# A change to a kernel

A Trainium2 kernel in raw Bass for eight cores. Each change is traced through the code before it is run; then its result is given, and at the end why.

## The inputs

From the reference program:

~~~python
D_MODEL = 2048
BATCH = 8
SEQ = 2048
DEPTH = 1
DEC_BATCH = 128
DEC_SEQ = 8
D_CONV = D_MODEL // 2
CONV_W = 3
HEAD_DIM = 64
D_ATTN = D_MODEL // 2
N_HEADS = D_ATTN // HEAD_DIM
N_KV_HEADS = N_HEADS // 4
GROUP = N_HEADS // N_KV_HEADS
D_KV = N_KV_HEADS * HEAD_DIM
WINDOW = 128
BLOCK = WINDOW
LN_EPS = 1e-5
ALPHA = (2 * DEPTH) ** 0.25
BETA = (8 * DEPTH) ** -0.25
NEG = -1e30
SPLIT_SIZES = (D_CONV, D_CONV, D_CONV, D_CONV, D_ATTN, D_KV, D_KV, D_ATTN, D_MODEL, D_MODEL)
D_IN_TOTAL = sum(SPLIT_SIZES)
SPLIT_OFFSETS = tuple(int(o) for o in np.cumsum(SPLIT_SIZES)[:-1])
def setup_inputs(seed: int = 0) -> dict:
    key = jax.random.key(seed)
    ks = jax.random.split(key, 16)
    f32 = jnp.float32
    col_scale = jnp.asarray(np.concatenate([
        np.full(D_CONV, 1.0), np.full(D_CONV, 1.0), np.full(D_CONV, BETA), np.full(D_CONV, 1.0),
        np.full(D_ATTN, 1.0), np.full(D_KV, 1.0), np.full(D_KV, BETA), np.full(D_ATTN, 1.0),
        np.full(D_MODEL, 1.0), np.full(D_MODEL, 1.0)]).astype(np.float32))
    x_prompt = jax.random.normal(ks[0], (BATCH, SEQ, D_MODEL), f32)
    x_sample = jax.random.normal(ks[1], (DEC_BATCH, DEC_SEQ, D_MODEL), f32)
    cache_k = jax.random.normal(ks[2], (DEPTH, DEC_BATCH, WINDOW, N_KV_HEADS, HEAD_DIM), f32)
    cache_v = jax.random.normal(ks[3], (DEPTH, DEC_BATCH, WINDOW, N_KV_HEADS, HEAD_DIM), f32) * BETA
    state_conv = jax.random.normal(ks[4], (DEPTH, DEC_BATCH, CONV_W - 1, D_CONV), f32) * BETA
    w_in = jax.random.normal(ks[5], (DEPTH, D_MODEL, D_IN_TOTAL), f32) * (D_MODEL ** -0.5) * col_scale
    conv_w = jax.random.normal(ks[6], (DEPTH, CONV_W, D_CONV), f32) * (CONV_W ** -0.5)
    attn_sinks = jax.random.normal(ks[7], (DEPTH, N_HEADS), f32) * 0.5
    w_conv_out = jax.random.normal(ks[8], (DEPTH, D_CONV, D_MODEL), f32) * (D_CONV ** -0.5) * BETA
    w_attn_out = jax.random.normal(ks[9], (DEPTH, D_ATTN, D_MODEL), f32) * (D_ATTN ** -0.5) * BETA
    w_out = jax.random.normal(ks[10], (DEPTH, D_MODEL, D_MODEL), f32) * (D_MODEL ** -0.5) * BETA
    ln_g = 1.0 + 0.02 * jax.random.normal(ks[11], (DEPTH, D_MODEL), f32)
    ln_b = 0.02 * jax.random.normal(ks[12], (DEPTH, D_MODEL), f32)
    return {"x_prompt": x_prompt, "x_sample": x_sample, "cache_k": cache_k, "cache_v": cache_v,
            "state_conv": state_conv, "w_in": w_in, "conv_w": conv_w, "attn_sinks": attn_sinks,
            "w_conv_out": w_conv_out, "w_attn_out": w_attn_out, "w_out": w_out,
            "ln_g": ln_g, "ln_b": ln_b}
~~~

## The kernel

This version passes the check below. Parts that the changes do not touch are left out, as marked.

~~~python
import numpy as np
from contextlib import ExitStack
import concourse.bass as bass
import concourse.mybir as mybir
from concourse.bass_utils import run_bass_kernel_spmd
F32, BF16 = mybir.dt.float32, mybir.dt.bfloat16
AF = mybir.ActivationFunctionType
ALU = mybir.AluOpType
D = 2048; DC = 1024; NH = 16; NKV = 4; HD = 64; WIN = 128
NCORES = 8; SEQ = 2048; NSEQ = 16; DS = 8
NTOK = SEQ + NSEQ * DS
ALPHA2 = 2.0 * float(2.0 ** 0.25)
LN_EPS4 = 4e-5
NEGBIG = -1e30
CUTS = [(0, 512), (512, 512), (1024, 512), (1536, 384), (1920, 256)]
NCUT = 5
TILES_OF = [range(0, 4), range(4, 8), range(8, 12), range(12, 15), range(15, 17)]
CUT_OF = [t // 4 if t < 12 else 3 if t < 15 else 4 for t in range(17)]
SLOPES = [2.0 ** (-8.0 * (h + 1) / NH) for h in range(NH)]
NRING = 8
HALVES = [(0, 1), (2, 3, 4)]
UNITS = [(0, j, rp) for j in range(2) for rp in range(2)] + [(16, j, sp) for j in range(2) for sp in range(2)] + \
        [(t, j, rp) for t in range(1, 16) for j in range(2) for rp in range(2)]
def head(j, half, r):
    return 4 * (2 * j + half) + r
GROUP = [("k", 0, 1), ("k", 1, 1), ("q", 0, 1), ("q", 1, 1)]
def work_order():
    w = [("setup",)]
    w += [("k", 0, 0), ("k", 1, 0), ("q", 0, 0), ("q", 1, 0), ("group",)] + GROUP
    w += [("q", b, n) for b in range(2, 8) for n in range(2)]
    w += [("v", t) for n in range(2) for t in TILES_OF[n]]
    for n in range(2, NCUT):
        w += [("k", j, n) for j in range(2)]
        w += [("v", t) for t in TILES_OF[n]]
        w += [("q", b, n) for b in range(8)]
    w += [("qs", j) for j in range(2)]
    nu, g = len(UNITS), 0
    def unit(k):
        return UNITS[k] if 0 <= k < nu else None
    for c in range(8):
        for n in range(NCUT):
            for part in range(4):
                w += [("c", c, n, part)]
                if part == 0:
                    w += [("cg", c, n)]
                if part == 1:
                    w += [("cu", c, n)]
                if part == 3:
                    w += [("ce", c, n)]
                k = g // 2
                if g % 2 == 0:
                    w += [("n", unit(k - 1)), ("pt", unit(k - 1))] if unit(k - 1) else []
                    w += [("s", unit(k))] if unit(k) else []
                    w += [("pv", unit(k - 3))] if unit(k - 3) else []
                g += 1
    assert (g // 2) - 3 >= nu
    w += [("z", b, n) for b in range(8) for n in range(NCUT)]
    w += [("d", e, n) for half in HALVES for e in range(16) for n in half]
    w += [("e", t, nb) for t in range(8) for nb in range(2)]
    prev = None
    for t in range(17):
        for nb in range(2 if t < 8 else 0, 4):
            w += [("e", t, nb)]
            if nb == (2 if t < 8 else 0) and prev is not None:
                w += [("lb", prev)]
        w += [("la", t)]
        prev = t
    w += [("last", q) for q in range(4)]
    return w
def ordinals(work):
    n, out = {}, {}
    for it in work:
        n[it[0]] = n.get(it[0], 0) + 1
        out[it] = n[it[0]]
    return out
def build_nc():
    nc = bass.Bass("TRN2", target_bir_lowering=False, dynamic_dma_scratch_size=8192)
    def din(name, shape):
        return nc.dram_tensor(name, list(shape), F32, kind="ExternalInput").ap()
    def dout(name, shape):
        return nc.dram_tensor(name, list(shape), F32, kind="ExternalOutput").ap()
    x_d = din("x", [NTOK, D])
# ... lines 83 to 97 left out
    ss_d = din("nslope", [128, 4])
    y_d = dout("y", [NTOK, D])
    ko_d = dout("ko", [128, 512])
    vo_d = dout("vo", [2, 128, 256])
    cst_d = dout("cst", [128, 8 * 34])
    ks_d = dout("ks", [NSEQ, WIN - DS, 256])
    vs_d = dout("vs", [NSEQ, WIN - DS, 256])
    WORK = work_order()
    ORD = ordinals(WORK)
    with ExitStack() as es:
        def sb(name, shape, dt):
            return es.enter_context(nc.sbuf_tensor(name, list(shape), dt))
        def sem(name):
            return es.enter_context(nc.semaphore(name))
        XT = sb("XT", [128, 16 * NTOK], BF16)
        YC = sb("YC", [128, 8 * NTOK], BF16)
        QA = sb("QA", [128, 8 * NTOK], BF16)
        KV = sb("KV", [128, 2 * NTOK + 17 * 256], BF16)
        RING = sb("RING", [128, NRING, 2048], BF16)
        negd = sb("negd", [128, 256], BF16)
        TABS = sb("TABS", [128, 1024], BF16)
        nsnk = sb("nsnk", [128, 16], F32)
        nsnks = sb("nsnks", [128, 8], F32)
        nslope = sb("nslope_sb", [128, 4], F32)
        qscale = sb("qscale_sb", [128, 8], F32)
        cwt = sb("cwt", [128, 8, 3], F32)
        csall = sb("csall", [128, 8, 34], F32)
        us = sb("us", [128, NSEQ, 10], F32)
        nm = sb("nm", [128, 2, 4], F32)
        den = sb("den", [128, 2, 4], F32)
        rden = sb("rden", [128, 2, 4], F32)
        SCR = sb("SCR", [128, 6180], F32)
        ps = es.enter_context(nc.psum_tensor("ps", [128, 8, 512], F32))
        qT = QA[:, :].rearrange("p (k t) -> p k t", k=8)
        ycT = YC[:, :].rearrange("p (k t) -> p k t", k=8)
        wq = YC[:, 0:8 * 2048].rearrange("p (b k j) -> p b k j", b=8, k=16)
        kout = YC[:, 16384:17408].bitcast(F32).rearrange("p (j t) -> p j t", j=2)
        kcT = YC[:, 4352:8448].rearrange("p (j s t) -> p j s t", j=2, s=NSEQ)
        vc = YC[:, 8704:12800].rearrange("p (s e) -> p s e", s=NSEQ)
        qs = YC[:, 13056:14080].rearrange("p (j s r t) -> p j s r t", j=2, s=NSEQ, r=4)
        qsf = YC[:, 13056:14080].rearrange("p (j c) -> p j c", j=2)
        kT = KV[:, 0:2 * NTOK].rearrange("p (j t) -> p j t", j=2)
        vT = KV[:, 2 * NTOK:].rearrange("p (t e) -> p t e", t=17)
        tbuf = [SCR[:, 0:1040].rearrange("p (i s) -> p i s", i=4), SCR[:, 1040:2080].rearrange("p (i s) -> p i s", i=4)]
        Pn = [b_.rearrange("p (i s) -> p i s", i=4) for b_ in (SCR[:, 2080:2592].bitcast(BF16), YC[:, 15232:16256])]
        PTs = [b_.rearrange("p (c s) -> p c s", c=8) for b_ in (SCR[:, 2592:3104].bitcast(BF16), SCR[:, 3104:3616].bitcast(BF16), YC[:, 16256:17280])]
        ubuf2 = [SCR[:, 3616 + 514 * i:4130 + 514 * i] for i in range(2)]
        ubuf = [b_[:, 2:514] for b_ in ubuf2]
        gcs = SCR[:, 4644:5156]
        szb = [SCR[:, 5156:5668], gcs]
        t1b = SCR[:, 5668:6180]
        vout = gcs.rearrange("p (i e) -> p i e", i=2)
        tabs = TABS[:, :].rearrange("p (a s) -> p a s", a=4)
        dga = [SCR[:, 512 * i:512 * (i + 1)] for i in range(4)]
        mg = {0: KV[:, 0:8192], 1: SCR[:, 2048:6144].bitcast(BF16), 2: XT[:, 0:8192], 3: XT[:, 8192:14336]}
        mg = {n: mg[n].rearrange("p (k t) -> p k t", k=16) for n in mg}
        YCf = YC[:, :].bitcast(F32).rearrange("p (k t) -> p k t", k=8)
        QAf = QA[:, :].bitcast(F32).rearrange("p (k t) -> p k t", k=8)
        wo0 = qT[:, :, 0:1024]
        wo1 = RING[:, 4:8, :].rearrange("p s (k j) -> p s k j", k=4)
        wo23 = XT[:, 16384:32768].rearrange("p (b k j) -> p b k j", b=2, k=16)
        pre01 = [YCf[:, :, 512:1024], QAf[:, :, 512:1024]]
        pre23 = [XT[:, 14336:16384].bitcast(F32), XT[:, 32768:34816].bitcast(F32)]
        gvec = YCf[:, :, 256:512]
        bvec = SCR[:, 0:2048]
        yt = [RING[:, 2 * i:2 * i + 2, :].rearrange("p s e -> p (s e)").bitcast(F32) for i in range(2)]
        TABSf = TABS[:, :].bitcast(F32)
        stat = TABSf[:, 0:408].rearrange("p (t c s) -> p t c s", t=17, c=4)
        mv = TABSf[:, 408:442].rearrange("p (t s) -> p t s", t=17)
        nmean = TABSf[:, 442:459]
        rs = TABSf[:, 459:476]
        nmr = TABSf[:, 476:493]
        def merged(n, kc):
            if n == 4:
                return ycT[:, kc // 2, (kc % 2) * 256:(kc % 2) * 256 + 256]
            return mg[n][:, kc, :]
        def pre(t, nb):
            return pre01[nb][:, t % 8, :] if nb < 2 else pre23[t % 2][:, (nb - 2) * 512:(nb - 1) * 512]
        def xcut(n):
            o, w = CUTS[n]
            return XT[:, 16 * o:16 * (o + w)].rearrange("p (k t) -> p k t", k=16)
        def bank(b):
            return ps[:, b, :]
        def bankb(b):
            return ps[:, b, :].bitcast(BF16)
        def slot(i):
            return RING[:, i % NRING, :].rearrange("p (k j) -> p k j", k=16)
        d_qs = sem("d_qs"); d_const = sem("d_const"); d_tab = sem("d_tab")
        d_xq = [[sem("d_xq%d_%d" % (n, q)) for q in range(4)] for n in range(2)]
        d_x = {n: sem("d_x%d" % n) for n in range(2, NCUT)}
        d_q = [sem("d_q%d" % i) for i in range(8)]
        d_w = [sem("d_w%d" % i) for i in range(NRING)]
        d_cache = sem("d_cache"); d_keep = sem("d_keep"); d_ko = sem("d_ko"); d_vo = sem("d_vo"); d_cst = sem("d_cst")
        d_wo = [sem("d_wo0"), None, sem("d_wo2"), sem("d_wo3")]
        d_gb = sem("d_gb")
        d_x01 = [sem("d_x01_%d" % i) for i in range(8)]
        d_x23 = [sem("d_x23_0"), sem("d_x23_1")]
        d_y = [sem("d_y0"), sem("d_y1")]
        p_k = sem("p_k"); p_v = sem("p_v"); p_q = sem("p_q"); p_c = sem("p_c"); p_z = sem("p_z"); p_d = sem("p_d")
        p_e = sem("p_e")
        p_s = sem("p_s"); d_pt = [sem("d_pt%d" % i) for i in range(3)]; p_pv = sem("p_pv")
        a_k = sem("a_k"); a_v = sem("a_v"); a_q = sem("a_q"); v_q = sem("v_q"); v_ko = sem("v_ko"); v_vo = sem("v_vo")
        v_neg = sem("v_neg"); v_qs = sem("v_qs")
        v_sk = sem("v_sk"); v_t = sem("v_t"); a_e = sem("a_e"); v_rd = sem("v_rd"); v_n = sem("v_n"); a_pv = sem("a_pv")
        a_cg = sem("a_cg"); v_cc = sem("v_cc"); v_cu = sem("v_cu"); a_cz = sem("a_cz"); v_t1 = sem("v_t1"); v_s1 = sem("v_s1"); v_s2 = sem("v_s2")
        v_t2 = sem("v_t2"); v_t3 = sem("v_t3"); v_ce = sem("v_ce"); a_cs = sem("a_cs")
        a_z = sem("a_z"); v_z1 = sem("v_z1"); v_z = sem("v_z")
        a_dc = sem("a_dc"); a_da = sem("a_da"); v_dc = sem("v_dc"); v_da = sem("v_da"); v_d = sem("v_d")
        v_e = sem("v_e"); v_b = sem("v_b")
        v_ag = sem("v_ag"); v_nm = sem("v_nm"); a_ln = sem("a_ln"); a_rs = sem("a_rs"); a_nr = sem("a_nr"); a_la = sem("a_la")
        v_lg = sem("v_lg"); g_lb = sem("g_lb"); v_l1 = sem("v_l1"); v_l2 = sem("v_l2")
        RINGLOADS = [(0, p_k, ORD[("k", 0, NCUT - 1)]), (1, p_k, ORD[("k", 1, NCUT - 1)]), (2, p_v, 17), (3, p_v, 17)]
        RINGLOADS += [(12 + 4 * c + part, p_c, ORD[("c", c, NCUT - 1, part)]) for c in range(8) for part in range(4)]
        RINGLOADS += [(44 + b, p_z, ORD[("z", b, NCUT - 1)]) for b in range(8)]
        for half in HALVES:
            for e_ in range(16):
                last = 4 * (ORD[("d", e_, half[-1])] - 1)
                RINGLOADS += [(52 + 3 * e_, p_d, last + 1), (53 + 3 * e_, p_d, last + 2), (54 + 3 * e_, p_d, last + 4)]
        RINGLOADS += [(100 + i, None, 0) for i in range(4)]
        R_CONV, R_Z, R_D, R_WO = 4, 36, (44, 92), 140
        QUARTERED = range(12, 40)
        def ring_ready(e, i):
            e.wait_ge(d_w[i % NRING], 16 * sum(4 if k in QUARTERED else 1 for k in range(i % NRING, i + 1, NRING)))
        QV, q_cnt = {}, [0, 0]
        for it in WORK:
            if it[0] == "q":
                k_ = (it[1] + it[2]) % 2
                q_cnt[k_] += 1
                QV[it] = (k_, q_cnt[k_])
        UN = {u: i for i, u in enumerate(UNITS)}
        XB, r_ = {}, 0
        for it in WORK:
            if it[0] in ("k", "v", "q", "z", "e"):
                XB[it] = r_ % 8
                r_ += 1
            elif it[0] == "d":
                XB[it] = r_ % 8
                r_ += 4
        BS, BPV = (4, 5), 7
        def unit_lo(u):
            return 128 if u[0] == 0 else 0
        def prog_pe(e):
            free = {b: [] for b in range(8)}
            def take(b, *until):
                for s, val in free[b]:
                    e.wait_ge(s, val)
                free[b] = list(until)
                return b
            for it in WORK:
                kind, o_ = it[0], ORD[it]
# ... lines 248 to 265 left out
                elif kind in ("k", "q", "z"):
# ... lines 267 to 274 left out
                    elif kind == "q":
                        e.wait_ge(d_q[b_], 16)
                        wv = wq[:, b_]
                        k_, val = QV[it]
# ... lines 279 to 335 left out
                elif kind == "pv":
# ... lines 337 to 339 left out
                    P = PTs[UN[u] % 3].rearrange("p (a r b) s -> p a b r s", a=2, r=2)
                    e.wait_ge(d_pt[UN[u] % 3], 16 * (UN[u] // 3 + 1))
                    e.wait_ge(a_v, ORD[("v", t)])
                    if t < 16:
# ... lines 344 to 348 left out
                    else:
# ... lines 350 to 354 left out
                        for si in range(2):
                            for sl in range(4):
                                for half in range(2):
# ... lines 358 to 360 left out
                                    ins = e.matmul(bank(b)[hs, c0:c0 + 32], lhsT=vc[:, 4 * (2 * h_ + si) + sl, g * 64:(g + 1) * 64], rhs=P[:, half, 0, si, 32 * sl:32 * sl + 32],
                                                   start=False, stop=si == 1 and sl == 3, tile_position=(0, half * 64))
                    ins.then_inc(p_pv, 1)
                elif kind == "c":
                    c, n, part = it[1:]
# ... lines 366 to 375 left out
                elif kind == "d":
                    ee, n = it[1:]
                    o, w = CUTS[n]
                    for part in range(4):
# ... lines 380 to 385 left out
                        else:
# ... lines 387 to 391 left out
                            for kc in range(8):
                                ins = e.matmul(bank(b)[:, 0:w], lhsT=slot(i)[:, 8 * (part - 2) + kc, :], rhs=src[:, kc, o:o + w], start=kc == 0, stop=kc == 7)
                        ins.then_inc(p_d, 1)
                elif kind == "e":
                    t, nb = it[1:]
# ... lines 397 to 402 left out
                    else:
                        e.wait_ge(d_wo[nb], 16)
                    e.wait_ge(v_d, ORD[("d", 15, n)])
                    for kc in range(16):
# ... lines 407 to 412 left out
                        ins = e.matmul(bank(b), lhsT=merged(n, kc)[:, off:off + 128], rhs=rhs, start=kc == 0, stop=kc == 15)
                    ins.then_inc(p_e, 1)
        def prog_act(e):
            e.wait_ge(d_qs, 16)
            for it in WORK:
                kind, o_ = it[0], ORD[it]
                if kind == "k":
                    j, n = it[1:]
                    o, w = CUTS[n]
                    e.wait_ge(p_k, o_)
                    e.activation(out=kT[:, j, o:o + w], in_=bank(XB[it])[:, 0:w], func=AF.Copy, bias=0.0, scale=1.0).then_inc(a_k, 1)
                elif kind == "v":
                    t = it[1]
                    e.wait_ge(p_v, o_)
                    e.activation(out=vT[:, t, :], in_=bank(XB[it])[:, 0:256], func=AF.Copy, bias=0.0, scale=1.0).then_inc(a_v, 1)
                elif kind == "q":
                    b_, n = it[1:]
                    if QV[it][0] == 1:
                        o, w = CUTS[n]
                        e.wait_ge(p_q, o_)
                        e.activation(out=qT[:, b_, o:o + w], in_=bank(XB[it])[:, 0:w], func=AF.Identity, bias=0.0,
                                     scale=qscale[:, b_:b_ + 1]).then_inc(a_q, 1)
                elif kind == "s":
                    u = it[1]
# ... lines 437 to 443 left out
                elif kind == "pv":
                    u = it[1]
                    t, j, h_ = u
                    e.wait_ge(p_pv, o_)
                    if t < 16:
                        e.activation(out=qT[:, 4 * j + 2 * h_:4 * j + 2 * h_ + 2, t * 128:(t + 1) * 128],
# ... lines 450 to 475 left out
                elif kind == "z":
# ... lines 477 to 481 left out
                    else:
                        e.wait_ge(v_ce, 8 * NCUT)
                    e.activation(out=szb[o_ % 2][:, 0:w], in_=bank(XB[it])[:, 0:w], func=AF.Tanh, bias=0.0, scale=0.5).then_inc(a_z, 1)
                elif kind == "d":
                    w = CUTS[it[2]][1]
                    k = 2 * (o_ % 2)
                    if o_ > 2:
                        e.wait_ge(v_d, o_ - 2)
                    e.wait_ge(p_d, 4 * (o_ - 1) + 1)
                    e.activation(out=dga[k][:, 0:w], in_=bank(XB[it])[:, 0:w], func=AF.Tanh, bias=0.0, scale=0.5).then_inc(a_dc, 1)
                    e.wait_ge(p_d, 4 * (o_ - 1) + 2)
                    e.activation(out=dga[k + 1][:, 0:w], in_=bank((XB[it] + 1) % 8)[:, 0:w], func=AF.Tanh, bias=0.0, scale=0.5).then_inc(a_da, 1)
                elif kind == "la":
                    t = it[1]
# ... lines 496 to 507 left out
                    for nb in range(2):
                        e.activation(out=yt[t % 2][:, nb * 512:(nb + 1) * 512], in_=pre(t, nb), func=AF.Identity, scale=rs[:, t:t + 1],
                                     bias=nmr[:, t:t + 1]).then_inc(a_la, 1)
                    e.activation(out=yt[t % 2][:, 1024:2048], in_=pre23[t % 2], func=AF.Identity, scale=rs[:, t:t + 1], bias=nmr[:, t:t + 1]).then_inc(a_la, 1)
        def prog_dve(e):
            e.wait_ge(d_qs, 16)
            for it in WORK:
                kind, o_ = it[0], ORD[it]
                if kind == "k":
                    j, n = it[1:]
                    if n == 4:
                        e.wait_ge(a_k, o_)
                        e.tensor_copy(out=kout[:, j, :], in_=bank(XB[it])[:, 0:256]).then_inc(v_ko, 1)
                elif kind == "v":
                    t = it[1]
                    if t >= 15:
                        e.wait_ge(a_v, o_)
                        e.tensor_copy(out=vout[:, t - 15, :], in_=bank(XB[it])[:, 0:256]).then_inc(v_vo, 1)
                elif kind == "q":
                    b_, n = it[1:]
                    if QV[it][0] == 0:
                        o, w = CUTS[n]
                        e.wait_ge(p_q, o_)
                        e.tensor_scalar(out=qT[:, b_, o:o + w], in0=bank(XB[it])[:, 0:w], scalar1=qscale[:, b_:b_ + 1], scalar2=None,
                                        op0=ALU.mult).then_inc(v_q, 1)
                elif kind == "qs":
                    j = it[1]
                    e.wait_ge(p_q, 8 * NCUT)
                    e.wait_ge(a_q, q_cnt[1])
                    e.wait_ge(v_q, q_cnt[0])
                    e.tensor_copy(out=qs[:, j], in_=qT[:, 4 * j:4 * j + 4, SEQ:NTOK].rearrange("p r (s t) -> p s r t", s=NSEQ)).then_inc(v_qs, 1)
                elif kind == "s":
                    u = it[1]
                    t, j, h_ = u
                    k, lo = UN[u] % 2, unit_lo(u)
                    if o_ == 1:
                        e.wait_ge(d_const, 16 * 5)
                        e.tensor_scalar(out=nsnk[:], in0=nsnk[:], scalar1=-1.0, scalar2=None, op0=ALU.mult).then_inc(v_neg, 1)
                        e.tensor_scalar(out=nsnks[:], in0=nsnks[:], scalar1=-1.0, scalar2=None, op0=ALU.mult).then_inc(v_neg, 1)
                        e.memset(Pn[0], 0.0).then_inc(v_neg, 1)
                        e.wait_ge(p_q, 8 * NCUT)
                        e.wait_ge(d_ko, 16)
                        e.memset(Pn[1], 0.0).then_inc(v_neg, 1)
                        e.wait_ge(v_neg, 4)
                        e.wait_ge(d_tab, 32)
                    if o_ > 2:
                        e.wait_ge(v_n, 4 * (o_ - 2))
                    sk = nsnk[:, (2 * j + h_) * 4:(2 * j + h_) * 4 + 4] if t < 16 else nsnks[:, 4 * j:4 * j + 4]
                    e.tensor_copy(out=tbuf[k][:, :, 256:257], in_=sk.rearrange("p (i o) -> p i o", o=1)).then_inc(v_sk, 1)
                    e.wait_ge(p_s, o_)
                    e.wait_ge(v_sk, o_)
                    for i in range(4):
                        half, ri = i // 2, i % 2
                        S = bank(BS[half])[:, ri * 256 + lo:ri * 256 + 256]
                        if t < 16:
                            e.tensor_tensor_reduce(out=tbuf[k][:, i, lo:256], in0=S, in1=negd[:, lo:256], scale=-SLOPES[head(j, half, 2 * h_ + ri)],
                                                   scalar=sk[:, i:i + 1], op0=ALU.add, op1=ALU.min, accum_out=nm[:, k, i:i + 1]).then_inc(v_t, 1)
                        else:
                            sq = 2 * h_ + ri
                            e.tensor_tensor_reduce(out=tbuf[k][:, i, 0:256], in0=S, in1=tabs[:, sq, :], scale=nslope[:, 2 * j + half:2 * j + half + 1],
                                                   scalar=sk[:, i:i + 1], op0=ALU.add, op1=ALU.min, accum_out=nm[:, k, i:i + 1]).then_inc(v_t, 1)
                elif kind == "n":
                    u = it[1]
                    k, lo = UN[u] % 2, unit_lo(u)
                    e.wait_ge(a_e, 4 * o_)
                    e.reciprocal(out=rden[:, k, :], in_=den[:, k, :]).then_inc(v_rd, 1)
                    e.wait_ge(v_rd, o_)
                    if o_ > 2:
                        e.wait_ge(d_pt[(UN[u] - 2) % 3], 16 * ((UN[u] - 2) // 3 + 1))
                    for i in range(4):
                        e.tensor_scalar(out=Pn[UN[u] % 2][:, i, lo:256], in0=tbuf[k][:, i, lo:256], scalar1=rden[:, k, i:i + 1], scalar2=None,
                                        op0=ALU.mult).then_inc(v_n, 1)
                elif kind == "cu":
                    c, n = it[1:]
                    w = CUTS[n][1]
                    u, up = ubuf[o_ % 2], ubuf[(o_ - 1) % 2]
                    wp = w if n < 4 else 128
                    if n == 0:
                        if c > 0:
                            e.wait_ge(a_cs, c)
# ... lines 588 to 592 left out
                    if n == 4:
# ... lines 594 to 596 left out
                        e.tensor_tensor(out=us[:, :, 2:10], in0=gcs[:, 128:256].rearrange("p (b t) -> p b t", b=NSEQ),
                                        in1=bank(1)[:, 128:256].rearrange("p (b t) -> p b t", b=NSEQ), op=ALU.mult)
                    e.tensor_tensor(out=u[:, 0:wp], in0=gcs[:, 0:wp], in1=bank(1)[:, 0:wp], op=ALU.mult).then_inc(v_cu, 1)
                elif kind == "ce":
                    c, n = it[1:]
# ... lines 602 to 608 left out
                    e.wait_ge(v_cc, ORD[("cu", c, n)])
                    for i, (tt, u0, u1, u2_) in enumerate(parts):
                        ins = e.tensor_scalar(out=tt, in0=u0, scalar1=cwt[:, c, 0:1], scalar2=None, op0=ALU.mult)
                    ins.then_inc(v_t1, 1)
                    e.wait_ge(a_cz, o_)
                    e.scalar_tensor_tensor(out=szb[0][:, 0:w], in0=szb[0][:, 0:w], scalar=1.0, in1=bank(3)[:, 0:w], op0=ALU.add, op1=ALU.mult).then_inc(v_s1, 1)
                    e.wait_ge(v_t1, o_)
                    for i, (tt, u0, u1, u2_) in enumerate(parts):
                        ins = e.scalar_tensor_tensor(out=tt, in0=u1, scalar=cwt[:, c, 1:2], in1=tt, op0=ALU.mult, op1=ALU.add)
                    ins.then_inc(v_t2, 1)
                    e.wait_ge(v_s1, o_)
                    e.tensor_tensor(out=szb[0][:, 0:w], in0=szb[0][:, 0:w], in1=bank(2)[:, 0:w], op=ALU.mult).then_inc(v_s2, 1)
                    e.wait_ge(v_t2, o_)
                    for i, (tt, u0, u1, u2_) in enumerate(parts):
                        ins = e.scalar_tensor_tensor(out=tt, in0=u2_, scalar=cwt[:, c, 2:3], in1=tt, op0=ALU.mult, op1=ALU.add)
                    ins.then_inc(v_t3, 1)
                    e.wait_ge(v_t3, o_)
                    e.wait_ge(v_s2, o_)
                    if c == 7 and n == 0:
                        e.wait_ge(p_pv, len(UNITS))
                    e.scalar_tensor_tensor(out=ycT[:, c, o:o + w], in0=t1b[:, 0:w], scalar=0.5, in1=szb[0][:, 0:w], op0=ALU.mult, op1=ALU.mult).then_inc(v_ce, 1)
                elif kind == "z":
                    b_, n = it[1:]
                    o, w = CUTS[n]
                    sz = szb[o_ % 2][:, 0:w]
                    e.wait_ge(a_z, o_)
                    e.scalar_tensor_tensor(out=sz, in0=sz, scalar=1.0, in1=bank(XB[it])[:, 0:w], op0=ALU.add, op1=ALU.mult).then_inc(v_z1, 1)
                    e.wait_ge(v_z1, o_)
                    e.wait_ge(a_pv, len(UNITS))
                    e.scalar_tensor_tensor(out=qT[:, b_, o:o + w], in0=sz, scalar=0.5, in1=qT[:, b_, o:o + w], op0=ALU.mult, op1=ALU.mult).then_inc(v_z, 1)
                elif kind == "d":
                    ee, n = it[1:]
                    o, w = CUTS[n]
                    k = 2 * (o_ % 2)
                    e.wait_ge(a_dc, o_)
                    e.wait_ge(p_d, 4 * (o_ - 1) + 3)
                    e.scalar_tensor_tensor(out=dga[k][:, 0:w], in0=dga[k][:, 0:w], scalar=1.0, in1=bank((XB[it] + 2) % 8)[:, 0:w], op0=ALU.add,
                                           op1=ALU.mult).then_inc(v_dc, 1)
                    e.wait_ge(a_da, o_)
                    e.wait_ge(p_d, 4 * o_)
                    e.scalar_tensor_tensor(out=dga[k + 1][:, 0:w], in0=dga[k + 1][:, 0:w], scalar=1.0, in1=bank((XB[it] + 3) % 8)[:, 0:w], op0=ALU.add,
                                           op1=ALU.mult).then_inc(v_da, 1)
                    e.wait_ge(v_dc, o_)
                    e.wait_ge(v_da, o_)
                    e.tensor_tensor(out=merged(n, ee), in0=dga[k][:, 0:w], in1=dga[k + 1][:, 0:w], op=ALU.add).then_inc(v_d, 1)
                elif kind == "e":
                    t, nb = it[1:]
                    if nb < 2:
                        e.wait_ge(d_x01[t % 8], 32 * (t // 8 + 1))
                    else:
                        e.wait_ge(d_x23[t % 2], 16 * (t // 2 + 1))
                    e.wait_ge(p_e, o_)
                    e.scalar_tensor_tensor(out=pre(t, nb), in0=pre(t, nb), scalar=ALPHA2, in1=bank(XB[it]), op0=ALU.mult, op1=ALU.add).then_inc(v_e, 1)
                    e.wait_ge(v_e, o_)
                    e.bn_stats(out=stat[:, t, nb, :], in_=pre(t, nb)).then_inc(v_b, 1)
                elif kind == "la":
                    t = it[1]
                    e.wait_ge(v_b, ORD[("e", t, 3)])
                    e.bn_aggr(out=mv[:, t, :], in_=stat[:, t]).then_inc(v_ag, 1)
                    e.wait_ge(v_ag, o_)
                    e.tensor_scalar(out=nmean[:, t:t + 1], in0=mv[:, t, 0:1], scalar1=-1.0, scalar2=None, op0=ALU.mult).then_inc(v_nm, 1)
                elif kind == "lb":
                    t = it[1]
                    e.wait_ge(a_la, 3 * o_)
                    e.wait_ge(d_gb, 32)
                    y8 = yt[t % 2].rearrange("p (k e) -> p k e", k=8)
                    e.tensor_tensor(out=y8, in0=y8, in1=gvec, op=ALU.mult).then_inc(v_lg, 1)
                elif kind == "last":
                    def first(q):
                        yq = yt[0][:, q * 512:(q + 1) * 512].rearrange("p (k e) -> p k e", k=2)
                        e.scalar_tensor_tensor(out=yq, in0=pre(16, q).rearrange("p (k e) -> p k e", k=2), scalar=nmean[:, 16:17],
                                               in1=gvec[:, 2 * q:2 * q + 2, :], op0=ALU.add, op1=ALU.mult).then_inc(v_l1, 1)
                    q = it[1]
                    if q == 0:
# ... lines 683 to 690 left out
                    e.scalar_tensor_tensor(out=yq, in0=yq, scalar=rs[:, 16:17], in1=bvec[:, q * 512:(q + 1) * 512], op0=ALU.mult,
                                           op1=ALU.add).then_inc(v_l2, 1)
        def prog_pool(e):
            def ring_load(i):
                src, _, _ = RINGLOADS[i]
                if i >= NRING:
                    _, s, val = RINGLOADS[i - NRING]
                    e.wait_ge(s, val)
                src_ap = w_d[src] if i < R_WO else wo_d[1][:, (i - R_WO) * 2048:(i - R_WO + 1) * 2048]
                e.dma_start(out=RING[:, i % NRING, :], in_=src_ap).then_inc(d_w[i % NRING], 16)
            def x_quarter(n, q):
                lo = 16 * CUTS[n][0] + 2048 * q
                e.dma_start(out=XT[:, lo:lo + 2048], in_=xt_d[:, lo:lo + 2048]).then_inc(d_xq[n][q], 16)
            def q_load(b_):
                e.dma_start(out=YC[:, b_ * 2048:(b_ + 1) * 2048], in_=w_d[4 + b_]).then_inc(d_q[b_], 16)
            x_quarter(0, 0)
            ring_load(0)
# ... lines 708 to 723 left out
            for i in range(4, 8):
                ring_load(i)
            e.wait_ge(p_q, 8 * NCUT)
            e.wait_ge(d_ko, 16)
            e.dma_start(out=YC[:, 4352:8448], in_=ckt_d[:, :]).then_inc(d_cache, 16)
            e.dma_start(out=vc, in_=cv_d.rearrange("b s e -> s b e")).then_inc(d_cache, 16)
            for i in range(8, 12):
# ... lines 731 to 735 left out
                    e.wait_ge(s, val)
                e.wait_ge(p_c, 20 * (q // 16 + 1) + (q % 16) * 20 // 16)
                e.dma_start(out=RING[:, i % NRING, quarter * 512:(quarter + 1) * 512],
                            in_=w_d[RINGLOADS[i][0]][:, quarter * 512:(quarter + 1) * 512]).then_inc(d_w[i % NRING], 16)
            for i in range(40, R_WO + 4):
                ring_load(i)
                if i == R_D[1] + 12:
                    e.wait_ge(p_d, 4 * 16 * len(HALVES[0]))
                    e.dma_start(out=wo0, in_=wo_d[0].rearrange("p (k j) -> p k j", k=8)).then_inc(d_wo[0], 16)
            e.wait_ge(p_d, 4 * 16 * NCUT)
            for nb in range(2, 4):
                e.dma_start(out=XT[:, nb * 8192:(nb + 1) * 8192], in_=wo_d[nb]).then_inc(d_wo[nb], 16)
            e.wait_ge(d_gb, 32)
            for t in range(16):
                e.wait_ge(v_lg, t + 1)
                e.tensor_tensor(out=yt[t % 2], in0=yt[t % 2], in1=bvec, op=ALU.add).then_inc(g_lb, 1)
        def prog_sp(e):
            e.dma_start(out=qscale[:], in_=qs_d[:, :]).then_inc(d_qs, 16)
            e.wait_ge(p_v, 1)
# ... lines 755 to 757 left out
            e.wait_ge(v_ko, 2)
            e.dma_start(out=ko_d[:, :], in_=YC[:, 16384:17408].bitcast(F32)).then_inc(d_ko, 16)
            e.wait_ge(v_vo, 2)
            for i in range(2):
                e.dma_start(out=vo_d[i], in_=vout[:, i, :]).then_inc(d_vo, 16)
            def transpose(u):
                k = UN[u]
                e.wait_ge(v_n, 4 * (k + 1))
                if k >= 3:
                    e.wait_ge(p_pv, k - 2)
                e.dma_start_transpose(out=PTs[k % 3], in_=Pn[k % 2].rearrange("p i s -> p (i s)")).then_inc(d_pt[k % 3], 16)
            for u in UNITS[:9]:
                transpose(u)
            e.dma_start(out=ks_d[:, :, :], in_=ck_d[:, DS:WIN, :]).then_inc(d_keep, 16)
            e.dma_start(out=vs_d[:, :, :], in_=cv_d[:, DS:WIN, :]).then_inc(d_keep, 16)
            for u in UNITS[9:]:
                transpose(u)
            e.wait_ge(a_cs, 8)
            e.dma_start(out=cst_d.rearrange("p (c r) -> p c r", c=8), in_=csall[:]).then_inc(d_cst, 16)
            def x01_load(t):
                for nb in range(2):
                    e.dma_start(out=pre(t, nb), in_=x_d[t * 128:(t + 1) * 128, nb * 512:(nb + 1) * 512]).then_inc(d_x01[t % 8], 16)
            def x23_load(t):
                e.dma_start(out=pre23[t % 2], in_=x_d[t * 128:(t + 1) * 128, 1024:2048]).then_inc(d_x23[t % 2], 16)
            e.wait_ge(p_d, 4 * 16 * NCUT)
            for t in range(8):
                x01_load(t)
            x23_load(0)
            x23_load(1)
            e.wait_ge(v_d, 16 * NCUT)
            e.dma_start(out=gvec, in_=g_d.rearrange("p (k e) -> p k e", k=8)).then_inc(d_gb, 16)
            e.dma_start(out=bvec, in_=b_d[:, :]).then_inc(d_gb, 16)
            for t in range(16):
                e.wait_ge(a_la, 3 * (t + 1))
                if t + 2 < 17:
                    x23_load(t + 2)
                if t + 8 < 17:
                    x01_load(t + 8)
# ... lines 796 to 840 left out
_NC_CACHE = {}
def kernel(x_prompt, x_sample, cache_k, cache_v, state_conv, w_in, conv_w, attn_sinks,
# ... lines 843 to 850 left out
    def blk(w):
        nk = w.shape[0] // 128
        return w.reshape(nk, 128, 128).transpose(1, 0, 2).reshape(128, nk * 128)
    def cols(c0):
        return blk(w_in[:, c0:c0 + 128])
# ... lines 856 to 893 left out
    R = res.results
    y_prompt = np.stack([R[c]["y"][0:SEQ] for c in range(NCORES)]).astype(f32)
    y_sample = np.concatenate([R[c]["y"][SEQ:].reshape(NSEQ, DS, D) for c in range(NCORES)], axis=0).astype(f32)
    def natural(c):
        return R[c]["ko"].reshape(128, 2, 256).transpose(2, 1, 0).reshape(256, NKV, HD)
    def state(c):
        return R[c]["cst"].reshape(128, 8, 34).transpose(2, 1, 0).reshape(34, DC)
# ... lines 901 to 910 left out
~~~

## The check

Each version is built for the chip and then run in the instruction-level simulator with its race detector on. The run must end, and the outputs must be finite and agree with the reference within bounds. A version can fail by a data race, a semaphore race, a deadlock, NaN or inf, wrong values, a read of memory that it has not written, or a refusal by the build. The simulator fills memory that was never written with NaN and refuses most reads of bytes that still belong to an earlier tile. The race detector takes semaphore waits and drains, with what follows from them, as order. Queue order serves between TensorE's matmuls and transposes, except in the row-tile case below; on another engine it does not order a compute instruction's write after an earlier compute instruction's read, whatever the distance. It also counts as data races, when nothing orders them, two engines on one PSUM bank and 32-partition quadrant, reads included; two matmuls from different row tiles of one tiling mode into one bank and quadrant; and two Pool instructions in which different Q7 cores both read or both write the same 16 partitions, the cores being counted from each operand's start partition. A wait on an engine's compute instruction covers its earlier compute instructions. Most reads of SBUF or PSUM bytes last written under another tensor's name are refused, padding included.

## Change 1, to the kernel above

~~~diff
--- before.py
+++ after.py
@@ -47,13 +47,12 @@
                     w += [("cu", c, n)]
                 if part == 3:
                     w += [("ce", c, n)]
-                k = g // 2
-                if g % 2 == 0:
-                    w += [("n", unit(k - 1)), ("pt", unit(k - 1))] if unit(k - 1) else []
-                    w += [("s", unit(k))] if unit(k) else []
-                    w += [("pv", unit(k - 3))] if unit(k - 3) else []
-                g += 1
-    assert (g // 2) - 3 >= nu
+                if part == 0 or part == 2 and n < 4:
+                    w += [("n", unit(g - 1)), ("pt", unit(g - 1))] if unit(g - 1) else []
+                    w += [("pv", unit(g - 3))] if unit(g - 3) else []
+                    w += [("s", unit(g))] if unit(g) else []
+                    g += 1
+    assert g - 3 >= nu
     w += [("z", b, n) for b in range(8) for n in range(NCUT)]
     w += [("d", e, n) for half in HALVES for e in range(16) for n in half]
     w += [("e", t, nb) for t in range(8) for nb in range(2)]
@@ -104,6 +103,7 @@
     vs_d = dout("vs", [NSEQ, WIN - DS, 256])
     WORK = work_order()
     ORD = ordinals(WORK)
+    UN = {u: i for i, u in enumerate(UNITS)}
     with ExitStack() as es:
         def sb(name, shape, dt):
             return es.enter_context(nc.sbuf_tensor(name, list(shape), dt))
@@ -115,6 +115,7 @@
         KV = sb("KV", [128, 2 * NTOK + 17 * 256], BF16)
         RING = sb("RING", [128, NRING, 2048], BF16)
         negd = sb("negd", [128, 256], BF16)
+        PT2 = sb("PT2", [128, 1024], BF16)
         TABS = sb("TABS", [128, 1024], BF16)
         nsnk = sb("nsnk", [128, 16], F32)
         nsnks = sb("nsnks", [128, 8], F32)
@@ -139,8 +140,10 @@
         kT = KV[:, 0:2 * NTOK].rearrange("p (j t) -> p j t", j=2)
         vT = KV[:, 2 * NTOK:].rearrange("p (t e) -> p t e", t=17)
         tbuf = [SCR[:, 0:1040].rearrange("p (i s) -> p i s", i=4), SCR[:, 1040:2080].rearrange("p (i s) -> p i s", i=4)]
-        Pn = [b_.rearrange("p (i s) -> p i s", i=4) for b_ in (SCR[:, 2080:2592].bitcast(BF16), YC[:, 15232:16256])]
-        PTs = [b_.rearrange("p (c s) -> p c s", c=8) for b_ in (SCR[:, 2592:3104].bitcast(BF16), SCR[:, 3104:3616].bitcast(BF16), YC[:, 16256:17280])]
+        PTs = [b_.rearrange("p (c s) -> p c s", c=8) for b_ in (SCR[:, 2592:3104].bitcast(BF16), SCR[:, 3104:3616].bitcast(BF16), PT2[:, :])]
+        def Pn(u):
+            odd = YC[:, 15232:16256] if UN[u] < 8 else TABS[:, :]
+            return (odd if UN[u] % 2 else SCR[:, 2080:2592].bitcast(BF16)).rearrange("p (i s) -> p i s", i=4)
         ubuf2 = [SCR[:, 3616 + 514 * i:4130 + 514 * i] for i in range(2)]
         ubuf = [b_[:, 2:514] for b_ in ubuf2]
         gcs = SCR[:, 4644:5156]
@@ -173,6 +176,8 @@
             return mg[n][:, kc, :]
         def pre(t, nb):
             return pre01[nb][:, t % 8, :] if nb < 2 else pre23[t % 2][:, (nb - 2) * 512:(nb - 1) * 512]
+        def xin(t, nb):
+            return pre(0, nb + 2) if t == 0 and nb < 2 else pre(t, nb)
         def xcut(n):
             o, w = CUTS[n]
             return XT[:, 16 * o:16 * (o + w)].rearrange("p (k t) -> p k t", k=16)
@@ -189,7 +194,7 @@
         d_w = [sem("d_w%d" % i) for i in range(NRING)]
         d_cache = sem("d_cache"); d_keep = sem("d_keep"); d_ko = sem("d_ko"); d_vo = sem("d_vo"); d_cst = sem("d_cst")
         d_wo = [sem("d_wo0"), None, sem("d_wo2"), sem("d_wo3")]
-        d_gb = sem("d_gb")
+        d_gb = sem("d_gb"); d_xe = sem("d_xe")
         d_x01 = [sem("d_x01_%d" % i) for i in range(8)]
         d_x23 = [sem("d_x23_0"), sem("d_x23_1")]
         d_y = [sem("d_y0"), sem("d_y1")]
@@ -224,7 +229,6 @@
                 k_ = (it[1] + it[2]) % 2
                 q_cnt[k_] += 1
                 QV[it] = (k_, q_cnt[k_])
-        UN = {u: i for i, u in enumerate(UNITS)}
         XB, r_ = {}, 0
         for it in WORK:
             if it[0] in ("k", "v", "q", "z", "e"):
@@ -544,10 +548,10 @@
                         e.wait_ge(d_const, 16 * 5)
                         e.tensor_scalar(out=nsnk[:], in0=nsnk[:], scalar1=-1.0, scalar2=None, op0=ALU.mult).then_inc(v_neg, 1)
                         e.tensor_scalar(out=nsnks[:], in0=nsnks[:], scalar1=-1.0, scalar2=None, op0=ALU.mult).then_inc(v_neg, 1)
-                        e.memset(Pn[0], 0.0).then_inc(v_neg, 1)
+                        e.memset(Pn(UNITS[0]), 0.0).then_inc(v_neg, 1)
                         e.wait_ge(p_q, 8 * NCUT)
                         e.wait_ge(d_ko, 16)
-                        e.memset(Pn[1], 0.0).then_inc(v_neg, 1)
+                        e.memset(Pn(UNITS[1]), 0.0).then_inc(v_neg, 1)
                         e.wait_ge(v_neg, 4)
                         e.wait_ge(d_tab, 32)
                     if o_ > 2:
@@ -575,7 +579,7 @@
                     if o_ > 2:
                         e.wait_ge(d_pt[(UN[u] - 2) % 3], 16 * ((UN[u] - 2) // 3 + 1))
                     for i in range(4):
-                        e.tensor_scalar(out=Pn[UN[u] % 2][:, i, lo:256], in0=tbuf[k][:, i, lo:256], scalar1=rden[:, k, i:i + 1], scalar2=None,
+                        e.tensor_scalar(out=Pn(u)[:, i, lo:256], in0=tbuf[k][:, i, lo:256], scalar1=rden[:, k, i:i + 1], scalar2=None,
                                         op0=ALU.mult).then_inc(v_n, 1)
                 elif kind == "cu":
                     c, n = it[1:]
@@ -624,8 +628,6 @@
                     ins.then_inc(v_t3, 1)
                     e.wait_ge(v_t3, o_)
                     e.wait_ge(v_s2, o_)
-                    if c == 7 and n == 0:
-                        e.wait_ge(p_pv, len(UNITS))
                     e.scalar_tensor_tensor(out=ycT[:, c, o:o + w], in0=t1b[:, 0:w], scalar=0.5, in1=szb[0][:, 0:w], op0=ALU.mult, op1=ALU.mult).then_inc(v_ce, 1)
                 elif kind == "z":
                     b_, n = it[1:]
@@ -653,12 +655,14 @@
                     e.tensor_tensor(out=merged(n, ee), in0=dga[k][:, 0:w], in1=dga[k + 1][:, 0:w], op=ALU.add).then_inc(v_d, 1)
                 elif kind == "e":
                     t, nb = it[1:]
-                    if nb < 2:
-                        e.wait_ge(d_x01[t % 8], 32 * (t // 8 + 1))
+                    if t == 0 and nb < 2:
+                        e.wait_ge(d_xe, 16)
+                    elif nb < 2:
+                        e.wait_ge(d_x01[t % 8], 32 * (t // 8 + (t % 8 > 0)))
                     else:
                         e.wait_ge(d_x23[t % 2], 16 * (t // 2 + 1))
                     e.wait_ge(p_e, o_)
-                    e.scalar_tensor_tensor(out=pre(t, nb), in0=pre(t, nb), scalar=ALPHA2, in1=bank(XB[it]), op0=ALU.mult, op1=ALU.add).then_inc(v_e, 1)
+                    e.scalar_tensor_tensor(out=pre(t, nb), in0=xin(t, nb), scalar=ALPHA2, in1=bank(XB[it]), op0=ALU.mult, op1=ALU.add).then_inc(v_e, 1)
                     e.wait_ge(v_e, o_)
                     e.bn_stats(out=stat[:, t, nb, :], in_=pre(t, nb)).then_inc(v_b, 1)
                 elif kind == "la":
@@ -742,7 +746,7 @@
                 if i == R_D[1] + 12:
                     e.wait_ge(p_d, 4 * 16 * len(HALVES[0]))
                     e.dma_start(out=wo0, in_=wo_d[0].rearrange("p (k j) -> p k j", k=8)).then_inc(d_wo[0], 16)
-            e.wait_ge(p_d, 4 * 16 * NCUT)
+            e.wait_ge(p_e, 3)
             for nb in range(2, 4):
                 e.dma_start(out=XT[:, nb * 8192:(nb + 1) * 8192], in_=wo_d[nb]).then_inc(d_wo[nb], 16)
             e.wait_ge(d_gb, 32)
@@ -765,13 +769,11 @@
                 e.wait_ge(v_n, 4 * (k + 1))
                 if k >= 3:
                     e.wait_ge(p_pv, k - 2)
-                e.dma_start_transpose(out=PTs[k % 3], in_=Pn[k % 2].rearrange("p i s -> p (i s)")).then_inc(d_pt[k % 3], 16)
-            for u in UNITS[:9]:
+                e.dma_start_transpose(out=PTs[k % 3], in_=Pn(u).rearrange("p i s -> p (i s)")).then_inc(d_pt[k % 3], 16)
+            for u in UNITS:
                 transpose(u)
             e.dma_start(out=ks_d[:, :, :], in_=ck_d[:, DS:WIN, :]).then_inc(d_keep, 16)
             e.dma_start(out=vs_d[:, :, :], in_=cv_d[:, DS:WIN, :]).then_inc(d_keep, 16)
-            for u in UNITS[9:]:
-                transpose(u)
             e.wait_ge(a_cs, 8)
             e.dma_start(out=cst_d.rearrange("p (c r) -> p c r", c=8), in_=csall[:]).then_inc(d_cst, 16)
             def x01_load(t):
@@ -779,11 +781,14 @@
                     e.dma_start(out=pre(t, nb), in_=x_d[t * 128:(t + 1) * 128, nb * 512:(nb + 1) * 512]).then_inc(d_x01[t % 8], 16)
             def x23_load(t):
                 e.dma_start(out=pre23[t % 2], in_=x_d[t * 128:(t + 1) * 128, 1024:2048]).then_inc(d_x23[t % 2], 16)
+            e.wait_ge(p_d, 4 * 16 * len(HALVES[0]))
+            e.dma_start(out=pre23[0], in_=x_d[0:128, 0:1024]).then_inc(d_xe, 16)
             e.wait_ge(p_d, 4 * 16 * NCUT)
-            for t in range(8):
+            for t in range(1, 8):
                 x01_load(t)
+            x23_load(1)
+            e.wait_ge(v_e, 2)
             x23_load(0)
-            x23_load(1)
             e.wait_ge(v_d, 16 * NCUT)
             e.dma_start(out=gvec, in_=g_d.rearrange("p (k e) -> p k e", k=8)).then_inc(d_gb, 16)
             e.dma_start(out=bvec, in_=b_d[:, :]).then_inc(d_gb, 16)
~~~

### Trace

1. The diff, hunk by hunk.
- `work_order`: attention slots move to part 0 of every cut and part 2 of cuts 0 to 3; `pv` now precedes `s`.
- `UN` is defined earlier.
- New SBUF tensor `PT2`, 2048 bytes per partition.
- `PTs[2]` moves from `YC` to `PT2`. `Pn` becomes a function: odd units use `YC` below index 8 and `TABS` from 9 on.
- `xin`, `d_xe`: tile 0's first half of x is read from `pre23[0]`.
- DVE: memsets and `n` follow `Pn(u)`; the `p_pv` wait in `ce` at c=7, n=0 goes; `e` gets new wait values.
- Pool: the wait before wo2/wo3 becomes `p_e` 3.
- SP: `d_keep` copies move after all transposes; early x load; x01 loads run from t=1; `x23_load(0)` follows `v_e` 2.

2. Slot count. Each c gives 5 + 4 = 9 slots, so g ends at 72. `UNITS` has 4 + 4 + 15·4 = 68. The assert reads 69 >= 68. `s(67)` falls at g=67, `n(67)` at 68, `pv(67)` at 70; all are emitted.

3. Can the new order deadlock? In slot g, PE does `pv(g-3)`, which needs transpose(g-3), which needs `v_n` 4·(g-2), produced by `n(g-3)` in slot g-2. The transpose's `p_pv` wait of k-2 is `pv(k-3)`, placed in slot k, while `n(k)` is in slot k+1. `n(g-1)` waits for `d_pt` of unit g-3, whose transpose needs `pv(g-6)`. ACT's `pv(g-3)` needs PE's `pv(g-3)`, which precedes `s(g)` on PE too. Every dependency goes backwards in `WORK`. First trips: g=0 does only `s(0)`; g=1 does `n(0)`, `s(1)`; g=3 does `n(2)`, `pv(0)`, `s(3)`. Last: g=70 does only `pv(67)`. No cycle in the printed lines.

4. Does `PT2` fit? In bytes: XT 69632, YC 34816, QA 34816, KV 17408, RING 32768 make 189440. negd 512, PT2 2048, TABS 2048 give 194048. nsnk 64, nsnks 32, nslope 16, qscale 32, cwt 96 give 194288. csall 1088 and us 640 give 196016; nm, den, rden add 96, giving 196112; SCR 24720 gives 220832. The Trainium skill gives 224 KiB active per partition less the descriptor scratch; the kernel asks for 8192 scratch, leaving at most 229376 - 8192 = 221184. At most 352 bytes remain. Rounding sizes up to 32 bytes adds 32 (nslope and SCR); up to 64 adds 288, total 221120. It fits with sizes rounded up to 32 bytes. The DMA transpose wants a 32-byte aligned destination: everything allocated before `PT2` is a multiple of 32 bytes.

5. `TABS` as odd `Pn`. The last reader of `tabs` is `s(7)` on DVE (units 4 to 7 have t=16). The first overwrite is `n(9)`. Is that write after read ordered, given that DVE queue order does not count? `n(9)` waits `a_e` 40, ACT's exponentials of unit 9, which consume what DVE's `v_t` instructions of `s(9)` wrote. ACT's wait lines are left out, but they sit in the unchanged part and must cover tbuf and nm written by `s(9)`; an ordered `s(9)` completion covers the earlier `s(7)`. Is unit 9 fully written? Units from 8 on have t >= 1, so `lo` is 0 and all four 256-wide rows are written before transpose(9). No memset is needed. Units 0 to 3 have lo=128 and still use the two memset buffers, `SCR` and `YC`.

6. Reuse inside the odd buffer: `n(11)` waits `d_pt[9%3]` for 16·4, the completion of transpose(9). The same formula holds at `n(67)`: unit 65 is `d_pt[2]`, 16·22. The move from YC to TABS between units 7 and 9 leaves these waits intact.

7. Later use of `TABS` by `stat`: `bn_stats` first writes in `e`. DVE's `z` waits `a_pv` for 68, which follows `p_pv` 68 and hence transpose(67). Same tensor name, so no foreign-name read.

8. The removed `p_pv` wait before YC row c=7 (15232 to 17407). Old occupants: odd `Pn` at 15232:16256 and `PTs[2]` at 16256:17280. The second is gone. The first is last read by transpose(7); `n(9)` waits `d_pt[1]` 48, which is exactly it, far ahead of c=7. The kout store is covered by DVE's `d_ko` 16. What else did that wait order? SCR `Pn`, `PTs` and tbuf become merged(1) and dga: `z` waits `a_pv` 68 before any `d`, and ACT's `z` waits `v_ce` 40, after `n(67)` at c=7, n=2. Closed.

9. Other YC aliases with 9 slots per c: kcT lies in rows 2 and 3, first written after g=18; `n(17)` there depends on `s(17)`, behind `s(7)` on PE. vc lies in rows 4 and 5, at g=36; `n(35)` waits transpose(33), which waited `p_pv` 31, past `pv(7)`. qs in row 6 is read by `s(7)`. Ordered.

10. Early x load: `pre23[0]` is XT 14336:16384, inside cut 1's x (8192:16384). SP waits `p_d` 4·16·2 = 128, all d of cuts 0 and 1. merged(2) ends at 8192 and merged(3) at 14336, so half 1 writes no byte there and reads x only from 16384 up. No overlap.

11. `e(0,0)` and `e(0,1)`: `xin` gives `pre(0,2)` and `pre(0,3)`, `pre23[0]` columns 0:512 and 512:1024, matching the load of x columns 0:1024. The output, `pre01[nb]` row 0, lies in YC and QA bf16 columns 1024:2048 of row 0, which PE read as `src` in d. DVE waits `p_e` 1, and the Trainium skill has matmuls complete in program order, so those reads are over. wo0 (columns 0:1024) and merged(4) (0:512) are disjoint. Operands are fp32 SBUF plus one PSUM input: legal.

12. `x23_load(0)` overwrites `pre23[0]` after `v_e` 2, exactly `e(0,1)` by the order (0,0),(0,1),(1,0). `e(0,2)` waits `d_x23[0]` 16, its first increment. Does SP stall on it? DVE needs only `d_xe` and `p_e` 2, and x01 loads 1 to 7 are already issued.

13. `d_x01` counts: index 0 is loaded for t=8 (32) and t=16 (64); waits give 32·(1+0) and 32·(2+0). t=1 waits 32, t=9 waits 64, t=15 waits 64. Load 16 follows `a_la` 27, after e(8) consumed its wait, so no other increment can meet it.

14. Pool's `p_e` 3: e(0,0), e(0,1), e(1,0) need wo0 and ring loads 140 to 143, all issued before that wait. It implies every d has completed, so XT 16384:32768 is free. wo2 and wo3 are needed only after the sixteen early e items. No cycle.

15. Forecast: no fault found. The riskiest new access is x in `pre23[0]`, closed by `p_d` 128 before it and `e.wait_ge(v_e, 2)` after it; the tightest budget is SBUF with at most 352 bytes left. The version is expected to pass.

Verdict before the run: it passes the check (chance of passing: 88 in 100).

### Result

The version passed the check. It also gave the right result on a Trainium2 chip.

## Why change 1 passed

A near version deadlocked:

~~~text
DeadlockException: Deadlock detected!
simulate(): machine quiescent with 5 timeline(s) still parked — deadlock:
  Core 0: PE waits for DVE, DVE waits for PE.
  Core 0: PE is stuck at I-5022 (EventSemaphore, just after kernel.py:348): v_t (Sem173) is 260 and must be >= 264. DVE I-18299 (ISA, kernel.py:564) would add 1, but comes 15 instructions after I-15615, where DVE is stuck; 11 more instructions would add to it.
  Core 0: DVE is stuck at I-15615 (EventSemaphore, just before kernel.py:630): p_pv (Sem163) is 64 and must be >= 68. PE I-5072 (Matmult, kernel.py:348) would add 1, but comes 50 instructions after I-5022, where PE is stuck; 3 more instructions would add to it.
[cut]
~~~

From that version to this one (the hunks that bear on the fault; 3 others are left out):

~~~diff
--- before.py
+++ after.py
@@ -115,4 +116,5 @@
         RING = sb("RING", [128, NRING, 2048], BF16)
         negd = sb("negd", [128, 256], BF16)
+        PT2 = sb("PT2", [128, 1024], BF16)
         TABS = sb("TABS", [128, 1024], BF16)
         nsnk = sb("nsnk", [128, 16], F32)
@@ -139,6 +141,8 @@
         vT = KV[:, 2 * NTOK:].rearrange("p (t e) -> p t e", t=17)
         tbuf = [SCR[:, 0:1040].rearrange("p (i s) -> p i s", i=4), SCR[:, 1040:2080].rearrange("p (i s) -> p i s", i=4)]
-        Pn = [b_.rearrange("p (i s) -> p i s", i=4) for b_ in (SCR[:, 2080:2592].bitcast(BF16), YC[:, 15232:16256])]
-        PTs = [b_.rearrange("p (c s) -> p c s", c=8) for b_ in (SCR[:, 2592:3104].bitcast(BF16), SCR[:, 3104:3616].bitcast(BF16), YC[:, 16256:17280])]
+        PTs = [b_.rearrange("p (c s) -> p c s", c=8) for b_ in (SCR[:, 2592:3104].bitcast(BF16), SCR[:, 3104:3616].bitcast(BF16), PT2[:, :])]
+        def Pn(u):
+            odd = YC[:, 15232:16256] if UN[u] < 8 else TABS[:, :]
+            return (odd if UN[u] % 2 else SCR[:, 2080:2592].bitcast(BF16)).rearrange("p (i s) -> p i s", i=4)
         ubuf2 = [SCR[:, 3616 + 514 * i:4130 + 514 * i] for i in range(2)]
         ubuf = [b_[:, 2:514] for b_ in ubuf2]
@@ -577,5 +580,5 @@
                         e.wait_ge(d_pt[(UN[u] - 2) % 3], 16 * ((UN[u] - 2) // 3 + 1))
                     for i in range(4):
-                        e.tensor_scalar(out=Pn[UN[u] % 2][:, i, lo:256], in0=tbuf[k][:, i, lo:256], scalar1=rden[:, k, i:i + 1], scalar2=None,
+                        e.tensor_scalar(out=Pn(u)[:, i, lo:256], in0=tbuf[k][:, i, lo:256], scalar1=rden[:, k, i:i + 1], scalar2=None,
                                         op0=ALU.mult).then_inc(v_n, 1)
                 elif kind == "cu":
@@ -626,6 +629,4 @@
                     e.wait_ge(v_t3, o_)
                     e.wait_ge(v_s2, o_)
-                    if c == 7 and n == 0:
-                        e.wait_ge(p_pv, len(UNITS))
                     e.scalar_tensor_tensor(out=ycT[:, c, o:o + w], in0=t1b[:, 0:w], scalar=0.5, in1=szb[0][:, 0:w], op0=ALU.mult, op1=ALU.mult).then_inc(v_ce, 1)
                 elif kind == "z":
@@ -769,5 +770,5 @@
                 if k >= 3:
                     e.wait_ge(p_pv, k - 2)
-                e.dma_start_transpose(out=PTs[k % 3], in_=Pn[k % 2].rearrange("p i s -> p (i s)")).then_inc(d_pt[k % 3], 16)
+                e.dma_start_transpose(out=PTs[k % 3], in_=Pn(u).rearrange("p i s -> p (i s)")).then_inc(d_pt[k % 3], 16)
             for u in UNITS:
                 transpose(u)
~~~

The most fragile place is YC row 7, bf16 columns 15232 to 17407, which `ce` fills from c=7, n=0. In the near version the odd `Pn` buffer and `PTs[2]` lay there until the last unit, so DVE kept `e.wait_ge(p_pv, len(UNITS))`, that is 68.

With nine slots per c, c=7, n=0 holds g=63 and 64, and `pv(67)` comes only at g=70, in n=3. The message fits. DVE has done `s(0)` to `s(64)`, so `v_t` is 4·65 = 260. PE has done `pv(63)`, so `p_pv` is 64, and it likely waits to start `s(66)` for `v_t` 264, which `s(65)` would supply behind DVE's wait.

This version removes that wait and its need. `PTs[2]` becomes `PT2`, and `Pn(u)` uses `TABS` for odd units from 9. The last attention read of row 7 is transpose(7)'s, covered by `n(9)`'s wait for `d_pt[1]` at 48. The starting kernel kept the wait safely: ten slots per c put `pv(67)` at k=70, part 0 of c=7, n=0, before `ce`.

The deciding rule comes from the code: a wait must not need work that follows it. The run shows the deadlock; dropping only the wait is not run.

The trace in hindsight. The forecast was right. Step 8 decided it: it found `PTs[2]` gone from row 7 and the odd `Pn`'s last read there, transpose(7), closed by `d_pt[1]` 48. The trace did not say that keeping the removed wait would deadlock under step 2's slot order, although step 2's `pv(67)` at g=70 gives it. Step 15 named `pre23[0]` as the riskiest access, a smaller risk than row 7. Step 5 rested on ACT's left-out wait lines ("must cover tbuf and nm"). The pass settles, for the simulator, that doubt and the build's acceptance of the tight SBUF budget; the chip run gave the right result.

To carry over. When work items are spread later in a shared order, recount every wait for a final total against the slot where its last increment now falls. If such a wait is removed, list each buffer it protected and find the wait that now covers its last reader.
